# A change to a kernel

A Trainium2 kernel in raw Bass. Each change is traced through the code before it is run; then its result is given, and at the end why.

## The inputs

From the reference program:

~~~python
D_MODEL = 1024
BATCH = 1
SEQ = 512
DEPTH = 2
DEC_BATCH = 8
DEC_SEQ = 1
PAST_LEN = 256
PAGE_SIZE = 128
N_SSD_LAYERS = DEPTH // 2
N_ATTN_LAYERS = DEPTH - N_SSD_LAYERS
SSD_EXPAND = 2
SSD_D_INNER = SSD_EXPAND * D_MODEL
SSD_HEAD_DIM = 64
SSD_N_HEADS = SSD_D_INNER // SSD_HEAD_DIM
SSD_N_GROUPS = 4
SSD_HEADS_PER_GROUP = SSD_N_HEADS // SSD_N_GROUPS
SSD_D_STATE = 128
SSD_D_CONV = 4
SSD_CHUNK = 128
SSD_GN = SSD_N_GROUPS * SSD_D_STATE
SSD_CONV_DIM = SSD_D_INNER + 2 * SSD_GN
SSD_IN_DIM = SSD_D_INNER + SSD_CONV_DIM + SSD_N_HEADS
ATTN_N_HEADS = 8
ATTN_HEAD_DIM = D_MODEL // ATTN_N_HEADS // 2
ATTN_V_DIM = 2 * ATTN_HEAD_DIM
ATTN_QK_DIM = ATTN_N_HEADS * 2 * ATTN_HEAD_DIM
ATTN_VO_DIM = ATTN_N_HEADS * ATTN_V_DIM
ROT_DIM = ATTN_HEAD_DIM // 4
ROPE_THETA = 500000.0
Q_BLOCK = 128
D_FF = 4 * D_MODEL
RMS_EPS = 1e-6
kernel_name = 'yoco_mamba2_diffattn_decode_step'
~~~

The reference program's inputs, by name, type and shape:

~~~text
x_prompt: float32 [1, 512, 1024]
x_sample: float32 [8, 1, 1024]
state_ssm: float32 [1, 8, 32, 64, 128]
state_conv: float32 [1, 8, 3, 3072]
cache_k: float32 [20, 128, 8, 128]
cache_v: float32 [20, 128, 8, 128]
page_table: int32 [8, 2]
ssd_norm_pre: float32 [1, 1024]
ssd_norm_post: float32 [1, 1024]
ssd_w_in: float32 [1, 1024, 5152]
ssd_conv_w: float32 [1, 4, 3072]
ssd_conv_b: float32 [1, 3072]
ssd_dt_bias: float32 [1, 32]
ssd_a_log: float32 [1, 32]
ssd_d: float32 [1, 32]
ssd_gate_norm: float32 [1, 2048]
ssd_w_out: float32 [1, 2048, 1024]
mlp_norm_pre: float32 [2, 1024]
mlp_norm_post: float32 [2, 1024]
mlp_w_up: float32 [2, 1024, 4096]
mlp_w_down: float32 [2, 4096, 1024]
kv_norm: float32 [1024]
w_kv: float32 [1024, 2048]
attn_norm_pre: float32 [1, 1024]
attn_norm_post: float32 [1, 1024]
attn_w_q: float32 [1, 1024, 1024]
attn_lambda_q1: float32 [1, 64]
attn_lambda_k1: float32 [1, 64]
attn_lambda_q2: float32 [1, 64]
attn_lambda_k2: float32 [1, 64]
attn_subln: float32 [1, 128]
attn_w_o: float32 [1, 1024, 1024]
~~~

## The kernel

This version passes the check below. Parts that the changes do not touch are left out, as marked.

~~~python
import math
from contextlib import ExitStack
import concourse.bass as bass
from concourse import mybir
F32 = mybir.dt.float32
F32R = mybir.dt.float32r
I32 = mybir.dt.int32
ACT = mybir.ActivationFunctionType
ALU = mybir.AluOpType
AXX = mybir.AxisListType.X
P = 128
D = 1024
SEQ = 512
NB = 8
T = SEQ + NB
HALF = T // 2
KT = D // P
NH_SSD, NG, NCH = 32, 4, 4
NPAIR = NH_SSD // 2
HG = NH_SSD // NG
NCONV = 24
AH = 8
PAGES = 2
FF = 4096 // P
EPS = 1e-6
LAM_INIT = 0.8 - 0.6 * math.exp(-0.3)
QK_SCALE = 64.0 ** -0.5
PV = {}
# ... lines 29 to 34 left out
NPV = _at
C_ID, C_ONE, C_UP, C_SL, C_MASK, C_PERM = range(6)
GEMMS = [("xbc", 24, 1), ("z", 16, 1), ("out", 8, 2),
# ... lines 38 to 46 left out
NBLK = _b
BLOCKS = {n: k for n, _, k in GEMMS}
RAW, SPL = 4, 2
def build(nc, wblk, wdt, x_t, pvec, consts, rope, ssm_in, conv_in, kcache, vcache, ptab,
# ... lines 51 to 53 left out
    def at(name, shape, offset, dt=F32):
        return nc.alloc_sbuf_tensor_at(name, shape, dt, offset=base + offset)
    def sem(name):
        return ctx.enter_context(nc.semaphore(name))
    O_H, O_A, O_HID, O_Y, O_F = 0, 16640, 49920, 116480, 149760
    O_RAW, O_SPL, O_SM = 166400, 182784, 199168
# ... lines 60 to 62 left out
    hH = at("hidH", [P, 16, T], O_HID, F32R)
    hL = at("hidL", [P, 16, T], O_HID + 33280, F32R)
# ... lines 65 to 70 left out
    cst = at("cst", [P, 6, P], O_SM)
# ... lines 72 to 77 left out
    misc = at("misc", [P, 160], o + 6240)
# ... lines 79 to 128 left out
    qT = at("qT", [P, AH, T], O_Y + 16640)
# ... lines 130 to 135 left out
    ktile = at("ktile", [P, 4, AH, P], O_A + 16640)
    vtile = at("vtile", [P, 4, AH, P], O_HID + 33280)
    a0 = O_A
    rt1 = at("rt1", [P, T], O_HID + 54080)
    rt2 = at("rt2", [P, T], O_HID + 56160)
    qz = at("qz", [P, AH, NB, 2], a0)
    kz = at("kz", [P, AH, NB, 2], a0 + 512)
    sT = at("sT", [P, PAGES, P], a0 + 1024)
    sE = at("sE", [P, 257], a0 + 2048)
    satt = at("satt", [P, PAGES, 64], a0 + 3104)
    snb = at("snb", [P, 64], a0 + 3616)
    cmb = at("cmb", [P, 64], a0 + 3872)
    ov = at("ov", [P, 64], a0 + 4128)
    osq = at("osq", [P, 2, T], a0 + 4416)
    orr = at("orr", [P, 2, T], a0 + 8576)
    onm = at("onm", [P, KT, T], O_F)
    GP = [ctx.enter_context(nc.psum_tensor(f"GP{i}", [P, 2, 512], F32)) for i in range(2)]
    WP = [ctx.enter_context(nc.psum_tensor(f"WP{i}", [P, 2, 512], F32)) for i in range(2)]
    G = [GP[i // 2][:, i % 2, :] for i in range(4)]
    W = [WP[i // 2][:, i % 2, :] for i in range(4)]
    def cc(i):
        return cst[:, i, :]
    def pc(name, i=0, n=1):
        a = PV[name][0] + i
        return pv[:, a:a + n]
    HV = (slice(0, HALF), slice(HALF, T))
# ... lines 162 to 195 left out
        "score_mm", "score_max", "probs_exp", "att_ready", "att_transposed", "attT_ready", "av_mm", "o_ready"))
    lm_s, lm_mm, lm_e, lm_r = sem("lam_prod"), sem("lam_mm"), sem("lam_exp"), sem("lam_ready")
    pt_in = sem("ptab_in")
    kp_in = [sem(f"kpage_in{i}") for i in range(4)]
    vp_in = [sem(f"vpage_in{i}") for i in range(4)]
    kz_s = sem("kz_ready")
    qz_s, ss_mm, st_s, s2_mm, s2_s, sx_s, cm_s, sa_mm, sa_s, sv_mm, os_s = (sem(n) for n in (
        "qz_ready", "page_scores", "sT_ready", "score_rows", "row_max", "row_exp", "comb_ready", "satt_mm",
        "satt_ready", "page_av", "o_sample"))
    on_mm, or_s, ox_s, ohi, olo, cf_s, p1_s = (sem(n) for n in (
        "o_mm", "o_r", "o_normed", "o_hi", "o_lo", "coefs_ready", "map1_scaled"))
    oq = [sem("o_sq_even"), sem("o_sq_odd")]
    st_out, fin_out, kv_out, y_out = sem("conv_rows_out"), sem("final_state_out"), sem("kv_out"), sem("y_out")
    hs_out = [sem("hs_out0"), sem("hs_out1")]
    block = ctx.enter_context(nc.Block())
    class Own:
        def __init__(self, eng, s):
            self.eng, self.s, self.n = eng, s, 0
        def __call__(self, ins):
            self.n += 1
            ins.then_inc(self.s, 1)
            self.eng.wait_ge(self.s, self.n)
    def sub_norm(h, rsqrt):
        sc = nc.scalar
        sc.wait_ge(on_mm, h + 1)
        if h >= 2:
            sc.wait_ge(ox_s, h - 1)
        rsqrt(orr[:, h % 2, :], GP[h % 2], P, or_s)
    def gate_sums(m):
        return 3 * (m // 4) + m % 4 if m >= 0 else 0
    def gn_place(q):
        return (g_n[0], q // 3 + 1) if q % 3 == 0 else (g_n[1], q - q // 3)
    def gate_sq(sc, m):
        sc.wait_ge(z_g, m + 1)
        if m % 4 == 0:
            sc.activation(gs[:, m // 4, :], yT[:, m, :], ACT.Square).then_inc(z_sq, 1)
        else:
            if gate_sums(m - 2) > 0:
                sc.wait_ge(z_gs, gate_sums(m - 2))
            sc.activation(zq[:, m % 2, :], yT[:, m, :], ACT.Square).then_inc(z_sq, 1)
    def gate_sum(v, own, m):
        if m % 4:
            v.wait_ge(z_sq, m + 1)
            if gate_sums(m - 1):
                v.wait_ge(z_gs, gate_sums(m - 1))
            v.tensor_tensor(gs[:, m // 4, :], gs[:, m // 4, :], zq[:, m % 2, :], ALU.add).then_inc(z_gs, 1)
    dtb = dtt[:, :].rearrange("p (c h) -> p c h", c=NCH)
    deb = dex[:, 1, :].rearrange("p (c h) -> p c h", c=NCH)
    cdb = dex[:, 0, :].rearrange("p (c h) -> p c h", c=NCH)
    def hb(src, c, g):
        return src[:, c, g * HG:(g + 1) * HG].unsqueeze(2).broadcast_to([P, HG, 64])
    def r8(ap):
        return ap.rearrange("p (h e) -> p h e", h=HG)
    @block.sync
    def _(sp):
# ... lines 251 to 262 left out
        def stream(a, b):
            with sp.Fori(a // RAW, b // RAW) as i:
                for s in range(RAW):
                    sp.wait_ge(w_lo, i * RAW + (s + 1 - RAW))
                    sp.dma_start(raw[:, s, :], wblk[bass.ds(i * RAW + s, 1), :, :].rearrange("o p n -> p (o n)")
                                 ).then_inc(raw_in[s], 16)
# ... lines 269 to 295 left out
        def page(n, cache, dst, s):
            idx = sp.value_load(ptile[0:1, n:n + 1], min_val=0, max_val=cache.shape[0] - 1)
            sp.dma_start(dst[:, n % 4, :, :].rearrange("p h k -> p (h k)"),
                         cache[bass.ds(idx, 1), :, :].rearrange("o p n -> p (o n)")).then_inc(s[n % 4], 16)
# ... lines 300 to 304 left out
        for m in range(8 + RAW):
            b = vb + m
            sp.wait_ge(w_lo, b + 1 - RAW)
            sp.dma_start(raw[:, b % RAW, :], wblk[b, :, :]).then_inc(raw_in[b % RAW], 16)
            for n in range(4 + 2 * (m - 4), 6 + 2 * (m - 4)):
                if 4 <= n < NB * PAGES:
                    sp.wait_ge(ss_mm, n - 3)
                    page(n, kcache, ktile, kp_in)
        sp.wait_ge(blk, BLOCK0["o"])
        for n in range(NB * PAGES):
            if n >= 4:
                sp.wait_ge(sv_mm, n - 3)
            page(n, vcache, vtile, vp_in)
            if n == 3:
                sp.wait_ge(kq_s, 16)
                sp.dma_start(kt_out, kT[:, :, :]).then_inc(kv_out, 16)
            elif n == 7:
                sp.wait_ge(taken, TILE0["v"] + AH)
# ... lines 323 to 334 left out
    def _(pool):
        def split(i, s, first):
            d = s % SPL
            pool.wait_ge(raw_in[s], i * 16 + 16)
            if not (first and s < SPL):
                pool.wait_ge(blk, i * RAW + (s + 1 - SPL))
            pool.tensor_tensor(wH[:, d, :].rearrange("p (k n) -> p k n", k=8),
                               raw[:, s, :].rearrange("p (k n) -> p k n", k=8),
                               cst[:, C_ONE:C_ONE + 1, :].broadcast_to([P, 8, P]), ALU.mult).then_inc(w_hi, 1)
            pool.wait_ge(w_hi, i * RAW + (s + 1))
            pool.tensor_tensor(wL[:, d, :], raw[:, s, :], wH[:, d, :].bitcast(F32), ALU.subtract).then_inc(w_lo, 1)
        pool.wait_ge(in_one, 16)
        def stream(a, b):
            while a < b and (a % RAW or a == 0 or b - a < RAW):
                n = min(RAW, b) if a == 0 else 1
                for j in range(n):
                    split((a + j) // RAW, (a + j) % RAW, a == 0)
                a += n
            m = (b - a) // RAW
            if m > 1:
                with pool.Fori(a // RAW, a // RAW + m) as i:
                    for s in range(RAW):
                        split(i, s, False)
                a += m * RAW
            for j in range(a, b):
                split(j // RAW, j % RAW, False)
        def scale_output(p):
            pool.wait_ge(rp_s, p + 1)
            for m in range(KT):
                pool.tensor_tensor(fT[:, m, :], fT[:, m, :], rpost[:, :], ALU.mult).then_inc(fr_s, 1)
        stream(0, SPL)
        pool.wait_ge(r0, 1)
        pool.wait_ge(hg_s, KT)
        for t in range(1, KT, 2):
            pool.tensor_tensor(sq8[:, t, :], fT[:, t, :], rpre[:, :], ALU.mult).then_inc(ax[1], 1)
        stream(SPL, BLOCK0["z"] + SPL)
        def masked_adt(k):
            if k >= 2:
                pool.wait_ge(sg_mm, k - 1)
            for dst, src in ((uH, adH), (uL, adL)):
                pool.tensor_tensor(dst[:, k % 2, :].rearrange("p (c l) -> p c l", c=NCH),
                                   cst[:, C_UP:C_UP + 1, :].broadcast_to([P, NCH, P]),
                                   src[:, :].bitcast(F32).rearrange("p (c h) -> p c h", c=NCH)[:, :, k:k + 1]
                                   .broadcast_to([P, NCH, P]), ALU.mult).then_inc(ua_s, 1)
        pool.wait_ge(in_par, 32)
        pool.wait_ge(adt_s, 1)
        pool.wait_ge(dex_s, 1)
        for g in range(NG):
            masked_adt(8 * g)
            masked_adt(8 * g + 1)
            for c in range(NCH):
                pool.wait_ge(xd_s, g * NCH + c + 1)
                pool.tensor_tensor(r8(xde[:, c, :]), r8(xdt[:, c, :]), hb(deb, c, g), ALU.mult).then_inc(xe_s, 1)
            for k in range(8 * g + 2, 8 * g + 8):
                masked_adt(k)
# ... lines 390 to 392 left out
        for q in range(NPAIR):
            if q % 3:
                pool.wait_ge(g_r, q // 4 + 1)
                pool.tensor_tensor(yT[:, q, :], yT[:, q, :], rg[:, q // 4, :], ALU.mult).then_inc(g_n[1], 1)
        for p, nxt in enumerate(("up0a", "q", "up1a")):
            stream(at_, BLOCK0[nxt] + SPL)
            at_ = BLOCK0[nxt] + SPL
            scale_output(p)
            if p == 1:
                stream(at_, BLOCK0["o"] + SPL)
                at_ = BLOCK0["o"] + SPL
                pool.wait_ge(o_s, AH * NCH)
                pool.wait_ge(os_s, 1)
                for h in range(1, AH, 2):
                    if h >= 2:
                        pool.wait_ge(on_mm, h - 1)
                    pool.tensor_tensor(osq[:, 1, :], oT[:, h, :], oT[:, h, :], ALU.mult).then_inc(oq[1], 1)
        stream(at_, NBLK)
        scale_output(3)
    @block.tensor
    def _(pe):
        def three(out, lh, ll, rh, rl, first, last):
            pe.matmul(out, lh, rh, start=first, stop=False)
            pe.matmul(out, lh, rl, start=False, stop=False)
            return pe.matmul(out, ll, rh, start=False, stop=last)
        def tile(name, m, b, inH, inL, wait_taken, each_k=None):
            nk = BLOCKS[name]
            par = m[1]
            if wait_taken:
                pe.wait_ge(taken, m[0] - 1)
            for kb in range(nk):
# ... lines 424 to 434 left out
                ins.then_inc(blk, 1)
        def gemm(name, inH, inL, after=None, each_k=None, tiles=None, inside=None):
            n = dict((a, b) for a, b, _ in GEMMS)[name]
            nk, m0, b0 = BLOCKS[name], TILE0[name], BLOCK0[name]
            def one(m, hook=None):
                tile(name, (m0 + m, (m0 + m) % 2), (b0 + m * nk, b0 + m * nk), inH, inL, m0 + m >= 2, hook)
            if after is not None:
                for m in range(n):
                    one(m, each_k if m == 0 else inside and (lambda k, m=m: inside(m, k)))
                    after(m)
                return
            a, e = tiles or (0, n)
            if a == 0:
                one(0, each_k)
                one(1)
                a = 2
            with pe.Fori(a // 2, e // 2) as i:
                for u in range(2):
                    tile(name, (i * 2 + (m0 + u), (m0 + u) % 2), (i * (2 * nk) + (b0 + u * nk), b0 + u * nk),
                         inH, inL, True)
# ... lines 455 to 566 left out
        def group_sum(g):
            pe.wait_ge(z_gs, 3 * (g + 1))
            if g == 0:
                pe.wait_ge(bc_s, 16)
            elif g >= 2:
                pe.wait_ge(g_r, g - 1)
            for h in range(2):
                ins = pe.matmul(W[2 * (g % 2) + h][:, 0:HALF], cc(C_ONE), gs[:, g, HV[h]], start=True, stop=True)
            ins.then_inc(g_mm, 1)
        def z_next(m):
            if m < 15:
                z_after(m + 1)
            if m == 14:
                group_sum(0)
                group_sum(1)
        gemm("z", aH, aL, after=z_next)
        for g in range(2, NG):
            group_sum(g)
        gemm("out", hH, hL, each_k=lambda k: pe.wait_ge(g_lo, k + 1))
        def post_sum(p):
            pe.wait_ge(accf, 8 * p + 8)
            for h in range(2):
                ins = pe.matmul(W[h][:, 0:HALF], cc(C_ONE), acc[:, HV[h]], start=True, stop=True)
            ins.then_inc(ps_mm, 1)
        def next_k(p):
            def each(k):
                pe.wait_ge(sqh, 8 * p + k + 1)
                for h in range(2):
                    ins = pe.matmul(W[2 + h][:, 0:HALF], cc(C_ONE), sqt[:, k % 2, HV[h]], start=k == 0, stop=k == 7)
                ins.then_inc(pr_mm, 1)
                pe.wait_ge(alo, KT + 8 * p + k + 1)
            return each
        def mlp(l):
            for v, s in enumerate("ab"):
                gemm(f"up{l}{s}", aH, aL, each_k=next_k(2 * l) if v == 0 else None)
                gemm(f"down{l}{s}", hH, hL, each_k=lambda k: pe.wait_ge(u_lo, 32 * l + 16 * v + k + 1))
        post_sum(0)
        mlp(0)
        post_sum(1)
        def rotate(n):
            src = qT if n < 8 else kT
            pe.wait_ge(taken, TILE0["q"] + (n // 8 + 1) * 8)
            if n:
                pe.wait_ge(kq_s, n)
            for h in range(2):
                ins = pe.matmul(W[h][:, 0:HALF], cc(C_PERM), src[:, n % 8, HV[h]], start=True, stop=True)
            ins.then_inc(rt_mm, 1)
        def page_scores(b, k):
            if b == k == 0:
                pe.wait_ge(qz_s, 1)
            pg = k // 4
            n = PAGES * b + pg
            if k % 4 == 0:
                pe.wait_ge(kp_in[n % 4], 16 * (n // 4 + 1))
            for h in (2 * k % AH, 2 * k % AH + 1):
                c = pg * P + (h * NB + b) * 2
                ins = pe.matmul(W[2][:, c:c + 2], ktile[:, n % 4, h, :], qz[:, h, b, :], start=True, stop=True)
            if k % 4 == 3:
                ins.then_inc(ss_mm, 1)
        def v_transpose(h):
            pe.wait_ge(taken, TILE0["v"] + h + 1)
            if h:
                pe.wait_ge(vk_s, h)
            else:
                pe.wait_ge(lm_e, 1)
            for c in range(NCH):
                ins = pe.transpose(W[3][:, c * P:(c + 1) * P], vT[:, h, c * P:(c + 1) * P], cc(C_ID))
            ins.then_inc(vt_mm, 1)
        gemm("q", aH, aL, each_k=next_k(1))
        pe.wait_ge(r_s, 2)
        pe.wait_ge(lm_s, 1)
        pe.matmul(W[3][:, 0:2], cc(C_ONE), misc[:, 0:2], start=True, stop=True).then_inc(lm_mm, 1)
        gemm("k", hH, hL, after=rotate, each_k=lambda k: pe.wait_ge(qlo, k + 1))
        def v_after(m):
            rotate(8 + m)
            if m:
                v_transpose(m - 1)
        gemm("v", hH, hL, after=v_after, each_k=lambda k: page_scores(0, k), inside=page_scores)
        v_transpose(AH - 1)
        def scores(n):
            h, i = divmod(n, NCH)
            w = (i + 1) * P
            if i == 0:
                pe.wait_ge(kq_s, AH + h + 1)
            if n >= 2:
                pe.wait_ge(ex_s, 2 * (n - 1))
            for j in range(2):
                ins = pe.matmul(G[2 * (n % 2) + j][:, 0:w], qT[64 * j:64 * j + 64, h, i * P:(i + 1) * P],
                                kT[64 * j:64 * j + 64, h, 0:w], start=True, stop=True)
            ins.then_inc(sc_mm, 1)
        def turn(n):
            pe.wait_ge(att_s, n + 1)
            if n >= 2:
                pe.wait_ge(at_s, n - 1)
            for kb in range(n % NCH + 1):
                ins = pe.transpose(W[n % 2][:, kb * P:(kb + 1) * P], pr[:, n % 4, 0, kb * P:(kb + 1) * P], cc(C_ID))
            ins.then_inc(at_mm, 1)
        def values(n):
            h, i = divmod(n, NCH)
            pe.wait_ge(at_s, n + 1)
            if n:
                pe.wait_ge(o_s, n)
            for kb in range(i + 1):
                ins = pe.matmul(W[2][:, 0:P], vtok[:, kb, h * P:(h + 1) * P], attT[:, n % 4, kb * P:(kb + 1) * P],
                                start=kb == 0, stop=kb == i)
            ins.then_inc(av_mm, 1)
        def page_value(n):
            p, h = divmod(n, AH)
            b, pg = divmod(p, PAGES)
            if n == 0:
                pe.wait_ge(sa_s, 1)
            if h == 0:
                pe.wait_ge(vp_in[p % 4], 16 * (p // 4 + 1))
            c = h * NB + b
            ins = pe.matmul(W[3][:, pg * 64 + c:pg * 64 + c + 1], vtile[:, p % 4, h, :], satt[:, pg, c:c + 1],
                            start=True, stop=True)
            if h == AH - 1:
                ins.then_inc(sv_mm, 1)
        scores(0)
        scores(1)
        pe.wait_ge(st_s, 1)
        pe.wait_ge(kz_s, 2)
        pe.wait_ge(vk_s, AH)
        for pg in range(PAGES):
            pe.transpose(W[3][:, pg * P:(pg + 1) * P], sT[:, pg, :], cc(C_ID))
        pe.matmul(W[3][:, 256:257], kz[:, :, :, :].rearrange("p h b j -> p (h b j)"), cst[:, C_ONE, 0:1],
                  start=True, stop=True).then_inc(s2_mm, 1)
        for n in range(AH * NCH + 4):
            if 2 <= n < AH * NCH:
                scores(n)
            if n == 1:
                pe.wait_ge(cm_s, 1)
                for pg in range(PAGES):
                    pe.matmul(W[3][:, 256 + pg * 64:320 + pg * 64], sE[:, pg * P:(pg + 1) * P], cmb[:, :],
                              start=True, stop=True)
                pe.matmul(W[3][:, 384:448], sE[:, 256:257].broadcast_to([P, P]), cmb[:, :], start=True, stop=True
                          ).then_inc(sa_mm, 1)
            q = 4 * (n - 2) if 2 <= n < AH * NCH + 2 else None
            if q is not None:
                page_value(q)
            if 3 <= n < AH * NCH + 3:
                turn(n - 3)
            if q is not None:
                page_value(q + 1)
                page_value(q + 2)
            if n >= 4:
                values(n - 4)
            if q is not None:
                page_value(q + 3)
        for h in range(AH):
            pe.wait_ge(oq[h % 2], h // 2 + 1)
            if h >= 2:
                pe.wait_ge(or_s, h - 1)
            for v in range(2):
                ins = pe.matmul(GP[h % 2][:, v, 0:HALF], cc(C_ONE), osq[:, h % 2, HV[v]], start=True, stop=True)
            ins.then_inc(on_mm, 1)
        gemm("o", aH, aL, each_k=lambda k: pe.wait_ge(olo, k + 1))
        post_sum(2)
        mlp(1)
        post_sum(3)
    @block.scalar
    def _(sc):
        own = Own(sc, act)
        A = sc.activation
        def rsqrt(dst, banks, n, signal):
            own(A(dst.rearrange("p (v t) -> p v t", v=2), banks[:, :, 0:HALF], ACT.Ln, scale=1.0 / n,
                  bias=misc[:, 8:9]))
            A(dst, dst, ACT.Exp, scale=-0.5).then_inc(signal, 1)
        LN_EXP = "natural_log_exp_and_others"
# ... lines 736 to 742 left out
        for t in range(KT):
            sc.wait_ge(ax[t % 2], t // 2 + 1)
            A(aH[:, t, :], sq8[:, t, :], ACT.Copy).then_inc(ahi, 1)
        A(ea[:, :], pv[:, PV["a_log"][0]:PV["a_col"][1]], ACT.Exp)
        def silu_tile(m):
            sc.wait_ge(cv, m + 1)
            dst = bcT[:, m, 0:SEQ] if m < 8 else yT[:, m - 8, 0:SEQ]
            A(dst, cacc[:, m % 2, :], ACT.Silu).then_inc(sil, 1)
# ... lines 751 to 793 left out
        def rows(dst, j, g):
            for hf in range(2):
                A(dst[:, 4 * hf:4 * hf + 4, :].rearrange("p b n -> p (b n)"), W[2 * j + hf][:, :],
                  ACT.Copy).then_inc(bc_s, 1)
# ... lines 798 to 846 left out
        def boundary(p, gpre, own_f):
# ... lines 848 to 870 left out
            if p == 1:
                for m in range(KT):
                    A(hH[:, m, :], hT[:, m, :], ACT.Copy, scale=pc("kv", m)).then_inc(qhi, 1)
            sc.wait_ge(pr_mm, 8 * p + 8)
            rsqrt(rpre[:, :], WP[1], D, r_s)
# ... lines 876 to 890 left out
        def hidden_hi(n, m):
            sc.wait_ge(u_sq, n + 1)
            A(hH[:, m, :], rsq[:, m % 2, :], ACT.Copy).then_inc(u_hi, 1)
        boundary(0, "mlp_pre0", True)
        mlp(0)
        boundary(1, "attn_pre", False)
        for n in range(16):
            nm, dst = ("q", qT) if n < 8 else ("k", kT)
            if n == 8:
                sc.wait_ge(lm_mm, 1)
                A(misc[:, 2:4], W[3][:, 0:2], ACT.Exp).then_inc(lm_e, 1)
            m = n % 8
            gb = 2 * ((TILE0[nm] + m) % 2)
            sc.wait_ge(blk, BLOCK0[nm] + m + 1)
            A(dst[:, m, HV[0]], G[gb][:, 0:HALF], ACT.Copy)
            A(dst[:, m, HV[1]], G[gb + 1][:, 0:HALF], ACT.Copy).then_inc(taken, 1)
        def vtok_copy(h):
            sc.wait_ge(vt_mm, h + 1)
            A(vtok[:, :, h * P:(h + 1) * P], W[3][:, :].rearrange("p (c n) -> p c n", c=NCH), ACT.Copy
              ).then_inc(vk_s, 1)
        for h in range(AH - 1):
            vtok_copy(h)
        sc.wait_ge(ss_mm, NB * PAGES)
        A(sT[:, :, :].rearrange("p g c -> p (g c)"), W[2][:, 0:2 * P], ACT.Copy).then_inc(st_s, 1)
        vtok_copy(AH - 1)
        sc.wait_ge(s2_s, 1)
        A(sE[:, :], W[3][:, 0:257], ACT.Exp, scale=QK_SCALE, bias=misc[:, 41:42], accum_out=misc[:, 42:43]
          ).then_inc(sx_s, 1)
        def exps(n):
            w = (n % NCH + 1) * P
            sc.wait_ge(mx_s, n + 1)
            if n >= 4:
                sc.wait_ge(at_mm, n - 3)
            for j in range(2):
                A(pr[:, n % 4, j, 0:w], G[2 * (n % 2) + j][:, 0:w], ACT.Exp, scale=QK_SCALE,
                  bias=misc[:, 20 + 2 * (n % 2) + j:21 + 2 * (n % 2) + j],
                  accum_out=misc[:, 30 + 2 * (n % 2) + j:31 + 2 * (n % 2) + j]).then_inc(ex_s, 1)
        def second_map(n):
            w, c = (n % NCH + 1) * P, 34 + 2 * (n % 2)
            sc.wait_ge(cf_s, n + 1)
            A(pr[:, n % 4, 1, 0:w], pr[:, n % 4, 1, 0:w], ACT.Copy, scale=misc[:, c + 1:c + 2]).then_inc(p1_s, 1)
        def attT_copy(n):
            w = (n % NCH + 1) * P
            sc.wait_ge(at_mm, n + 1)
            if n >= 4:
                sc.wait_ge(av_mm, n - 3)
            A(attT[:, n % 4, 0:w], W[n % 2][:, 0:w], ACT.Copy).then_inc(at_s, 1)
        def take_o(n):
            h, i = divmod(n, NCH)
            sc.wait_ge(av_mm, n + 1)
            A(oT[:, h, i * P:(i + 1) * P], W[2][:, 0:P], ACT.Copy).then_inc(o_s, 1)
        for n in range(AH * NCH + 5):
            if n >= 5:
# ... lines 944 to 946 left out
            if n == 1:
                sc.wait_ge(sa_mm, 1)
                A(satt[:, :, :].rearrange("p g c -> p (g c)"), W[3][:, 256:384], ACT.Copy)
                A(snb[:, :], W[3][:, 384:448], ACT.Copy).then_inc(sa_s, 1)
            if 1 <= n <= AH * NCH:
                second_map(n - 1)
# ... lines 953 to 956 left out
        for h in range(AH):
            sc.wait_ge(ox_s, h + 1)
            if h == 0:
                sc.wait_ge(or_s, AH)
                sc.wait_ge(ox_s, AH)
            A(aH[:, h, :], onm[:, h, :], ACT.Copy).then_inc(ohi, 1)
        boundary(2, "mlp_pre1", True)
        mlp(1)
        boundary(3, None, False)
    @block.vector
    def _(v):
        own = Own(v, dve)
        TT, STT, TS = v.tensor_tensor, v.scalar_tensor_tensor, v.tensor_scalar
        own(v.memset(misc[:, 8:9], EPS))
        own(v.memset(misc[:, 9:10], 1.0))
        v.wait_ge(in_pv, 16)
        for t in range(KT):
            v.wait_ge(in_x[t // 2], 16)
            TS(fT[:, t, :], hT[:, t, :], pc("ssd_pre", t), None, ALU.mult).then_inc(hg_s, 1)
        v.wait_ge(in_par, 32)
        own(v.tensor_copy(wdh[:, :, :], wdr[:, :, :]))
        TT(wdl[:, :, :], wdr[:, :, :], wdh[:, :, :].bitcast(F32), ALU.subtract).then_inc(wd_s, 1)
# ... lines 979 to 982 left out
        def first_x(t):
            TT(sq8[:, t, :], fT[:, t, :], rpre[:, :], ALU.mult).then_inc(ax[0], 1)
        def first_lo(t):
            v.wait_ge(ahi, t + 1)
            TT(aL[:, t, :], sq8[:, t, :], aH[:, t, :].bitcast(F32), ALU.subtract).then_inc(alo, 1)
# ... lines 988 to 998 left out
        for m in range(NCONV):
# ... lines 1000 to 1004 left out
            elif m == 7:
                v.wait_ge(dt_l, 1)
                STT(dts[:, :], dtu[:, :], 0.0, dtl[:, :], ALU.max, ALU.add).then_inc(dt_s, 1)
            elif m == 11:
                v.wait_ge(dt_tr, 1)
# ... lines 1010 to 1028 left out
        def sample_conv():
            v.wait_ge(cs_in, 16)
            v.wait_ge(taken, NCONV)
            for k in range(4):
                ins = TT(xsm[:, :, :, k], xs4[:, :, :, k],
                         pc("conv_w", 24 * k, 24).unsqueeze(2).broadcast_to([P, NCONV, NB]), ALU.mult)
                own(ins)
            own(v.tensor_reduce(xsc[:, :, :], xsm[:, :, :, :], AXX, ALU.add))
            TT(xsc[:, :, :], xsc[:, :, :], pc("conv_b", 0, 24).unsqueeze(2).broadcast_to([P, NCONV, NB]), ALU.add
               ).then_inc(scv, 1)
        def ssd_out(n):
            v.wait_ge(eb_s, n + 1)
            v.wait_ge(yo_mm, n + 1)
            own(TT(ebc[:, n % 2, P:SEQ], G[2 + n % 2][:, P:SEQ], ebc[:, n % 2, P:SEQ], ALU.mult))
            own(STT(yT[:, n, 0:SEQ], yT[:, n, 0:SEQ], pc("d", n), G[n % 2][:, :], ALU.mult, ALU.add))
            TT(yT[:, n, P:SEQ], yT[:, n, P:SEQ], ebc[:, n % 2, P:SEQ], ALU.add).then_inc(y_s, 1)
# ... lines 1045 to 1054 left out
            def decayed_cb(k):
                v.wait_ge(sg_s, k + 1)
                TT(dec[:, k % 4, :], dec[:, k % 4, :], cbm[:, :, :].rearrange("p c l -> p (c l)"), ALU.mult
                   ).then_inc(md_s, 1)
# ... lines 1059 to 1099 left out
        def gate_lo(q):
            v.wait_ge(g_hi, q + 1)
            STT(hL[:, q, :], yT[:, q, :], pc("gate", q), hH[:, q, :].bitcast(F32), ALU.mult, ALU.subtract
                ).then_inc(g_lo, 1)
# ... lines 1104 to 1109 left out
        def add_sq(m, first, sem_in, sem_out, base_):
            v.wait_ge(sem_in, base_ + m + 1)
            if m == 0:
                v.tensor_copy(acc[:, :], sqt[:, 0, :]).then_inc(sem_out, 1)
            else:
                v.wait_ge(sem_out, base_ + m)
                TT(acc[:, :], acc[:, :], sqt[:, m % 2, :], ALU.add).then_inc(sem_out, 1)
# ... lines 1117 to 1120 left out
            def lows(m):
                v.wait_ge(ahi, KT + 8 * p + m + 1)
                STT(aL[:, m, :], hT[:, m, :], pc(gpre, m), aH[:, m, :].bitcast(F32), ALU.mult, ALU.subtract
                    ).then_inc(alo, 1)
# ... lines 1125 to 1136 left out
        def mlp(l):
            v.wait_ge(r_s, 2 * l + 1)
            own(TT(r2[:, :], rpre[:, :], rpre[:, :], ALU.mult))
            def hidden_lo(n, m):
                v.wait_ge(u_hi, n + 1)
                TT(hL[:, m, :], rsq[:, m % 2, :], hH[:, m, :].bitcast(F32), ALU.subtract).then_inc(u_lo, 1)
            p = 1 + 2 * l
            for w, s in enumerate("ab"):
# ... lines 1145 to 1155 left out
                for m in range(KT):
# ... lines 1157 to 1163 left out
                    else:
                        own(TT(fT[:, m, HV[0]], fT[:, m, HV[0]], G[gb][:, 0:HALF], ALU.add))
                        TT(fT[:, m, HV[1]], fT[:, m, HV[1]], G[gb + 1][:, 0:HALF], ALU.add).then_inc(taken, 1)
                        v.wait_ge(taken, TILE0[name] + m + 1)
                        TT(fT[:, m, :], fT[:, m, :], r2[:, :], ALU.mult).then_inc(f_s, 1)
# ... lines 1169 to 1174 left out
        boundary(1, "mlp_post0", "attn_pre", False)
        v.memset(misc[:, 0:2], 0.0).then_inc(lm_r, 1)
        v.wait_ge(lm_r, 1)
        lam = PV["lam"][0]
        for j in range(2):
            ins = TT(misc[:, j:j + 1], pv[:, lam + 2 * j:lam + 2 * j + 1], pv[:, lam + 2 * j + 1:lam + 2 * j + 2],
                     ALU.mult)
            own(ins) if j == 0 else ins.then_inc(lm_s, 1)
        v.wait_ge(r_s, 2)
        v.wait_ge(rp_in, 16)
        for j in range(2):
            own(TT(ropt[:, j, :], ropt[:, j, :], rpre[:, :], ALU.mult))
        def rope_tile(n):
            x = (qT if n < 8 else kT)[:, n % 8, :]
            v.wait_ge(rt_mm, n + 1)
            own(TT(rt1[:, :], x, ropt[:, 0, :], ALU.mult))
            own(TT(rt2[:, :].rearrange("p (v t) -> p v t", v=2), WP[0][:, :, 0:HALF],
                   ropt[:, 1, :].rearrange("p (v t) -> p v t", v=2), ALU.mult))
            TT(x, rt1[:, :], rt2[:, :], ALU.add).then_inc(kq_s, 1)
            v.wait_ge(kq_s, n + 1)
        for n in range(AH):
            rope_tile(n)
        for j in range(2):
            ins = TS(qz[:, :, :, j], qT[:, :, SEQ:T], pc("jsel", j), None, ALU.mult)
            own(ins) if j == 0 else ins.then_inc(qz_s, 1)
        v.wait_ge(lm_e, 1)
        own(v.memset(misc[:, 4:5], 1.0))
        own(TT(misc[:, 5:6], misc[:, 3:4], misc[:, 2:3], ALU.subtract))
        own(TS(misc[:, 5:6], misc[:, 5:6], -LAM_INIT, None, ALU.add))
        for m in range(AH):
            v.wait_ge(blk, BLOCK0["v"] + m + 1)
            v.wait_ge(taken, TILE0["v"] + m)
            TT(vT[:, m, :].rearrange("p (v t) -> p v t", v=2), GP[(TILE0["v"] + m) % 2][:, :, 0:HALF],
               rpre[:, :].rearrange("p (v t) -> p v t", v=2), ALU.mult).then_inc(taken, 1)
            rope_tile(8 + m)
        v.wait_ge(qz_s, 1)
        for j in range(2):
            TT(kz[:, :, :, j], qz[:, :, :, j], kT[:, :, SEQ:T], ALU.mult).then_inc(kz_s, 1)
        v.wait_ge(s2_mm, 1)
        own(v.tensor_reduce(misc[:, 40:41], W[3][:, 0:257], AXX, ALU.max))
        TS(misc[:, 41:42], misc[:, 40:41], -QK_SCALE, None, ALU.mult).then_inc(s2_s, 1)
        v.wait_ge(sx_s, 1)
        own(v.reciprocal(misc[:, 43:44], misc[:, 42:43]))
        own(STT(misc[:, 44:45], pc("rowj", 1), misc[:, 5:6], pc("rowj", 0), ALU.mult, ALU.add))
        TS(cmb[:, :], pc("pairsel", 0, 64), misc[:, 44:45], misc[:, 43:44], ALU.mult, ALU.mult).then_inc(cm_s, 1)
        def maxima(n):
            i, w, g = n % NCH, (n % NCH + 1) * P, GP[n % 2]
            v.wait_ge(sc_mm, n + 1)
            own(TT(g[:, :, i * P:w], g[:, :, i * P:w], cst[:, C_MASK:C_MASK + 1, :].broadcast_to([P, 2, P]), ALU.add))
            own(v.tensor_reduce(misc[:, 24 + 2 * (n % 2):26 + 2 * (n % 2)], g[:, :, 0:w], AXX, ALU.max))
            TS(misc[:, 20 + 2 * (n % 2):22 + 2 * (n % 2)], misc[:, 24 + 2 * (n % 2):26 + 2 * (n % 2)], -QK_SCALE, None,
               ALU.mult).then_inc(mx_s, 1)
        def coefs(n):
            c = 34 + 2 * (n % 2)
            v.wait_ge(ex_s, 2 * n + 2)
            if n >= 2:
                v.wait_ge(att_s, n - 1)
            own(v.reciprocal(misc[:, c:c + 2], misc[:, c - 4:c - 2]))
            TT(misc[:, c:c + 2], misc[:, c:c + 2], misc[:, 4:6], ALU.mult).then_inc(cf_s, 1)
        def combine(n):
            w, c = (n % NCH + 1) * P, 34 + 2 * (n % 2)
            v.wait_ge(p1_s, n + 1)
            STT(pr[:, n % 4, 0, 0:w], pr[:, n % 4, 0, 0:w], misc[:, c:c + 1], pr[:, n % 4, 1, 0:w],
                ALU.mult, ALU.add).then_inc(att_s, 1)
        for n in range(AH * NCH + 2):
            if n < AH * NCH:
                maxima(n)
            if 1 <= n <= AH * NCH:
                coefs(n - 1)
            if n >= 2:
                combine(n - 2)
        v.wait_ge(sv_mm, NB * PAGES)
        own(TT(ov[:, :].rearrange("p (h b) -> p h b", h=AH), snb[:, :].rearrange("p (h b) -> p h b", h=AH),
               vT[:, :, SEQ:T], ALU.mult))
        own(TT(ov[:, :], ov[:, :], W[3][:, 0:64], ALU.add))
        TT(oT[:, :, SEQ:T], ov[:, :].rearrange("p (h b) -> p h b", h=AH),
           W[3][:, 64:128].rearrange("p (h b) -> p h b", h=AH), ALU.add).then_inc(os_s, 1)
        own(TS(misc[:, 46:47], pc("subln"), 1.0 - LAM_INIT, None, ALU.mult))
        def square(h):
            if h >= 2:
                v.wait_ge(on_mm, h - 1)
            TT(osq[:, 0, :], oT[:, h, :], oT[:, h, :], ALU.mult).then_inc(oq[0], 1)
        v.wait_ge(o_s, AH * NCH)
        v.wait_ge(os_s, 1)
        square(0)
        v.wait_ge(kv_out, 32)
        for h in range(AH):
            v.wait_ge(or_s, h + 1)
            if h % 2 == 0 and h + 2 < AH:
                square(h + 2)
            STT(onm[:, h, :], oT[:, h, :], misc[:, 46:47], orr[:, h % 2, :], ALU.mult, ALU.mult).then_inc(ox_s, 1)
        for h in range(AH):
            v.wait_ge(ohi, h + 1)
# ... lines 1268 to 1272 left out
def kernel(**inputs):
# ... lines 1274 to 1277 left out
    def blocks(w):
        k, n = w.shape
        return w.reshape(k // 1024, 8, P, n // P, P).transpose(3, 0, 2, 1, 4).reshape(-1, P, 1024)
# ... lines 1281 to 1283 left out
    def mlp(l):
        up, down = f["mlp_w_up"][l], f["mlp_w_down"][l]
        return [up[:, :2048], down[:2048], up[:, 2048:], down[2048:]]
# ... lines 1287 to 1290 left out
    def cols(v):
        return v.reshape(-1, P).T
    def conv_order(a):
        return np.concatenate([a[16:24], a[0:16]])
# ... lines 1295 to 1329 left out
    for h in (0, 8, 64, 72):
        rope[h:h + 8, 0] = np.cos(ang)
        rope[h:h + 8, 1] = np.sin(ang)
    ssm_in = f["state_ssm"][0].reshape(NB, NPAIR, P, P).transpose(1, 2, 0, 3)
    conv_in = conv_order(f["state_conv"][0].reshape(NB, 3, 24, P).transpose(2, 3, 0, 1)).transpose(1, 0, 2, 3)
    npg = f["cache_k"].shape[0]
    kcache = f["cache_k"].transpose(0, 3, 2, 1).reshape(npg, P, 1024)
    vcache = f["cache_v"].reshape(npg, P, 1024)
    ins = {"wblk": wblk, "wdt": wdt, "x_t": x_t, "pvec": pvec, "consts": consts, "rope": rope, "ssm_in": ssm_in,
           "conv_in": conv_in, "kcache": kcache, "vcache": vcache, "ptab": f["page_table"].reshape(1, -1)}
    outs = {"y_t": (P, KT, T), "pssm": (P, NG, 512), "pconv": (P, NCONV, 3), "kt_out": (P, AH, T), "vt_out": (P, AH, T),
            "sssm": (NPAIR, P, NB, P), "sconv": (P, NCONV, NB, 3)}
    nc = bacc.Bacc("TRN2", target_bir_lowering=False, num_devices=1)
    ins = {k: np.ascontiguousarray(a) for k, a in ins.items()}
    args = [nc.dram_tensor(k, a.shape, mybir.dt.from_np(a.dtype), kind="ExternalInput").ap() for k, a in ins.items()]
    args += [nc.dram_tensor(k, sh, F32, kind="ExternalOutput").ap() for k, sh in outs.items()]
    build(nc, *args)
    o = run_bass_kernel_spmd(nc, [ins], core_ids=[0]).results[0]
    def tokens(a):
        a = a.transpose(2, 1, 0)
        return a[:SEQ].reshape(1, SEQ, -1), a[SEQ:].reshape(NB, 1, -1)
    def unconv(a):
        return np.concatenate([a[8:24], a[0:8]])
# ... lines 1353 to 1361 left out
~~~

## The check

Each version is built for the chip and then run in the instruction-level simulator with its race detector on. The run must end, and the outputs must be finite and agree with the reference within bounds. A version can fail by a data race, a semaphore race, a deadlock, NaN or inf, wrong values, a read of memory that it has not written, or a refusal by the build. The simulator fills memory that was never written with NaN and refuses most reads of bytes that still belong to an earlier tile. The race detector takes semaphore waits and drains, with what follows from them, as order. Queue order serves between TensorE's matmuls and transposes, except in the row-tile case below; on another engine it does not order a compute instruction's write after an earlier compute instruction's read, whatever the distance. It also counts as data races, when nothing orders them, two engines on one PSUM bank and 32-partition quadrant, reads included; two matmuls from different row tiles of one tiling mode into one bank and quadrant; and two Pool instructions in which different Q7 cores both read or both write the same 16 partitions, the cores being counted from each operand's start partition. A wait on an engine's compute instruction covers its earlier compute instructions. Most reads of SBUF or PSUM bytes last written under another tensor's name are refused, padding included.

## Change 1, to the kernel above

~~~diff
--- before.py
+++ after.py
@@ -145,7 +145,10 @@
     satt = at("satt", [P, PAGES, 64], a0 + 3104)
     snb = at("snb", [P, 64], a0 + 3616)
     cmb = at("cmb", [P, 64], a0 + 3872)
-    ov = at("ov", [P, 64], a0 + 4128)
+    ov = at("ov", [P, 64], a0 + 1024)
+    kq = at("kq", [P, AH * P], a0 + 4128)
+    qb = at("qb", [P, 2, AH * P], a0 + 8224)
+    vrow = at("vrow", [P, 4 * P], a0 + 12736)
     osq = at("osq", [P, 2, T], a0 + 4416)
     orr = at("orr", [P, 2, T], a0 + 8576)
     onm = at("onm", [P, KT, T], O_F)
@@ -199,11 +202,12 @@
     kp_in = [sem(f"kpage_in{i}") for i in range(4)]
     vp_in = [sem(f"vpage_in{i}") for i in range(4)]
     kz_s = sem("kz_ready")
-    qz_s, ss_mm, st_s, s2_mm, s2_s, sx_s, cm_s, sa_mm, sa_s, sv_mm, os_s = (sem(n) for n in (
-        "qz_ready", "page_scores", "sT_ready", "score_rows", "row_max", "row_exp", "comb_ready", "satt_mm",
-        "satt_ready", "page_av", "o_sample"))
+    qz_s, ss_s, qb_mm, qb_s, s2_mm, s2_s, sx_s, cm_s, sa_mm, sa_s, sv_mm, pv_s, vr_s, vr_mm, os_s = (sem(n) for n in (
+        "qz_ready", "page_scores", "query_mm", "query_spread", "score_rows", "row_max", "row_exp", "comb_ready", "satt_mm",
+        "satt_ready", "page_av", "page_weighted", "value_rows", "value_columns", "o_sample"))
     on_mm, or_s, ox_s, ohi, olo, cf_s, p1_s = (sem(n) for n in (
         "o_mm", "o_r", "o_normed", "o_hi", "o_lo", "coefs_ready", "map1_scaled"))
+    pw_s = sem("page_products")
     oq = [sem("o_sq_even"), sem("o_sq_odd")]
     st_out, fin_out, kv_out, y_out = sem("conv_rows_out"), sem("final_state_out"), sem("kv_out"), sem("y_out")
     hs_out = [sem("hs_out0"), sem("hs_out1")]
@@ -308,12 +312,12 @@
             sp.dma_start(raw[:, b % RAW, :], wblk[b, :, :]).then_inc(raw_in[b % RAW], 16)
             for n in range(4 + 2 * (m - 4), 6 + 2 * (m - 4)):
                 if 4 <= n < NB * PAGES:
-                    sp.wait_ge(ss_mm, n - 3)
+                    sp.wait_ge(ss_s, n - 3)
                     page(n, kcache, ktile, kp_in)
         sp.wait_ge(blk, BLOCK0["o"])
         for n in range(NB * PAGES):
             if n >= 4:
-                sp.wait_ge(sv_mm, n - 3)
+                sp.wait_ge(sv_mm, n // PAGES - 1)
             page(n, vcache, vtile, vp_in)
             if n == 3:
                 sp.wait_ge(kq_s, 16)
@@ -401,6 +405,15 @@
             if p == 1:
                 stream(at_, BLOCK0["o"] + SPL)
                 at_ = BLOCK0["o"] + SPL
+                pool.wait_ge(sa_s, 1)
+                for b in range(NB):
+                    one, two = vtile[:, 2 * b % 4, :, :], vtile[:, (2 * b + 1) % 4, :, :]
+                    for pg, x in enumerate((one, two)):
+                        pool.wait_ge(vp_in[(2 * b + pg) % 4], 16 * (b // 2 + 1))
+                        pool.tensor_tensor(x, x, satt[:, pg, :].rearrange("p (h b) -> p h b", h=AH)[:, :, b:b + 1]
+                                           .broadcast_to([P, AH, P]), ALU.mult).then_inc(pw_s, 1)
+                    pool.wait_ge(pw_s, 2 * b + 2)
+                    pool.tensor_tensor(one, one, two, ALU.add).then_inc(pv_s, 1)
                 pool.wait_ge(o_s, AH * NCH)
                 pool.wait_ge(os_s, 1)
                 for h in range(1, AH, 2):
@@ -611,18 +624,19 @@
             for h in range(2):
                 ins = pe.matmul(W[h][:, 0:HALF], cc(C_PERM), src[:, n % 8, HV[h]], start=True, stop=True)
             ins.then_inc(rt_mm, 1)
-        def page_scores(b, k):
-            if b == k == 0:
+        def query(b, k):
+            if k % 4 < 3:
+                return
+            hf = k // 4
+            if b == hf == 0:
                 pe.wait_ge(qz_s, 1)
-            pg = k // 4
-            n = PAGES * b + pg
-            if k % 4 == 0:
-                pe.wait_ge(kp_in[n % 4], 16 * (n // 4 + 1))
-            for h in (2 * k % AH, 2 * k % AH + 1):
-                c = pg * P + (h * NB + b) * 2
-                ins = pe.matmul(W[2][:, c:c + 2], ktile[:, n % 4, h, :], qz[:, h, b, :], start=True, stop=True)
-            if k % 4 == 3:
-                ins.then_inc(ss_mm, 1)
+            else:
+                pe.wait_ge(qb_s, 2 * b + hf)
+            for h in range(4):
+                ins = pe.matmul(W[2][:, h * P:(h + 1) * P],
+                                qT[:, 4 * hf + h, SEQ + b:SEQ + b + 1].broadcast_to([P, P]), cc(C_ID),
+                                start=True, stop=True)
+            ins.then_inc(qb_mm, 1)
         def v_transpose(h):
             pe.wait_ge(taken, TILE0["v"] + h + 1)
             if h:
@@ -641,7 +655,7 @@
             rotate(8 + m)
             if m:
                 v_transpose(m - 1)
-        gemm("v", hH, hL, after=v_after, each_k=lambda k: page_scores(0, k), inside=page_scores)
+        gemm("v", hH, hL, after=v_after, each_k=lambda k: query(0, k), inside=query)
         v_transpose(AH - 1)
         def scores(n):
             h, i = divmod(n, NCH)
@@ -670,21 +684,16 @@
                 ins = pe.matmul(W[2][:, 0:P], vtok[:, kb, h * P:(h + 1) * P], attT[:, n % 4, kb * P:(kb + 1) * P],
                                 start=kb == 0, stop=kb == i)
             ins.then_inc(av_mm, 1)
-        def page_value(n):
-            p, h = divmod(n, AH)
-            b, pg = divmod(p, PAGES)
-            if n == 0:
-                pe.wait_ge(sa_s, 1)
-            if h == 0:
-                pe.wait_ge(vp_in[p % 4], 16 * (p // 4 + 1))
-            c = h * NB + b
-            ins = pe.matmul(W[3][:, pg * 64 + c:pg * 64 + c + 1], vtile[:, p % 4, h, :], satt[:, pg, c:c + 1],
-                            start=True, stop=True)
-            if h == AH - 1:
-                ins.then_inc(sv_mm, 1)
+        def page_values(b):
+            pe.wait_ge(pv_s, b + 1)
+            for hf in range(2):
+                ins = pe.matmul(W[3][64 * hf:64 * hf + NB, :], misc[:, 67 - b:75 - b],
+                                vtile[:, 2 * b % 4, 4 * hf:4 * hf + 4, :].rearrange("p h k -> p (h k)"),
+                                start=b == 0, stop=b == NB - 1)
+            ins.then_inc(sv_mm, 1)
         scores(0)
         scores(1)
-        pe.wait_ge(st_s, 1)
+        pe.wait_ge(ss_s, NB * PAGES)
         pe.wait_ge(kz_s, 2)
         pe.wait_ge(vk_s, AH)
         for pg in range(PAGES):
@@ -701,18 +710,18 @@
                               start=True, stop=True)
                 pe.matmul(W[3][:, 384:448], sE[:, 256:257].broadcast_to([P, P]), cmb[:, :], start=True, stop=True
                           ).then_inc(sa_mm, 1)
-            q = 4 * (n - 2) if 2 <= n < AH * NCH + 2 else None
-            if q is not None:
-                page_value(q)
             if 3 <= n < AH * NCH + 3:
                 turn(n - 3)
-            if q is not None:
-                page_value(q + 1)
-                page_value(q + 2)
             if n >= 4:
                 values(n - 4)
-            if q is not None:
-                page_value(q + 3)
+            if n >= 6 and (n - 6) % 4 == 0:
+                page_values((n - 6) // 4)
+        pe.wait_ge(vr_s, 2)
+        for h in range(AH):
+            a = 64 * (h // 4)
+            ins = pe.transpose(W[3][:, h * NB:(h + 1) * NB], vrow[a:a + NB, h % 4 * P:(h % 4 + 1) * P],
+                               cst[a:a + NB, C_ID, a:a + NB])
+        ins.then_inc(vr_mm, 1)
         for h in range(AH):
             pe.wait_ge(oq[h % 2], h // 2 + 1)
             if h >= 2:
@@ -908,10 +917,14 @@
             sc.wait_ge(vt_mm, h + 1)
             A(vtok[:, :, h * P:(h + 1) * P], W[3][:, :].rearrange("p (c n) -> p c n", c=NCH), ACT.Copy
               ).then_inc(vk_s, 1)
-        for h in range(AH - 1):
-            vtok_copy(h)
-        sc.wait_ge(ss_mm, NB * PAGES)
-        A(sT[:, :, :].rearrange("p g c -> p (g c)"), W[2][:, 0:2 * P], ACT.Copy).then_inc(st_s, 1)
+        for b in range(NB):
+            for hf in range(2):
+                sc.wait_ge(qb_mm, 2 * b + hf + 1)
+                if b >= 2:
+                    sc.wait_ge(ss_s, PAGES * (b - 1))
+                A(qb[:, b % 2, 4 * hf * P:4 * (hf + 1) * P], W[2][:, :], ACT.Copy).then_inc(qb_s, 1)
+            if b:
+                vtok_copy(b - 1)
         vtok_copy(AH - 1)
         sc.wait_ge(s2_s, 1)
         A(sE[:, :], W[3][:, 0:257], ACT.Exp, scale=QK_SCALE, bias=misc[:, 41:42], accum_out=misc[:, 42:43]
@@ -969,6 +982,8 @@
         TT, STT, TS = v.tensor_tensor, v.scalar_tensor_tensor, v.tensor_scalar
         own(v.memset(misc[:, 8:9], EPS))
         own(v.memset(misc[:, 9:10], 1.0))
+        own(v.memset(misc[:, 60:75], 0.0))
+        own(v.memset(misc[:, 67:68], 1.0))
         v.wait_ge(in_pv, 16)
         for t in range(KT):
             v.wait_ge(in_x[t // 2], 16)
@@ -1192,6 +1207,16 @@
                    ropt[:, 1, :].rearrange("p (v t) -> p v t", v=2), ALU.mult))
             TT(x, rt1[:, :], rt2[:, :], ALU.add).then_inc(kq_s, 1)
             v.wait_ge(kq_s, n + 1)
+        def page_scores(b):
+            v.wait_ge(qb_s, 2 * b + 2)
+            for pg in range(PAGES):
+                n = PAGES * b + pg
+                v.wait_ge(kp_in[n % 4], 16 * (n // 4 + 1))
+                if n:
+                    v.wait_ge(ss_s, n)
+                own(TT(kq[:, :], ktile[:, n % 4, :, :].rearrange("p h k -> p (h k)"), qb[:, b % 2, :], ALU.mult))
+                v.tensor_reduce(sT[:, pg, :].rearrange("p (h b j) -> p h b j", h=AH, b=NB)[:, :, b, :],
+                                kq[:, :].rearrange("p (h j e) -> p h j e", h=AH, j=2), AXX, ALU.add).then_inc(ss_s, 1)
         for n in range(AH):
             rope_tile(n)
         for j in range(2):
@@ -1207,6 +1232,7 @@
             TT(vT[:, m, :].rearrange("p (v t) -> p v t", v=2), GP[(TILE0["v"] + m) % 2][:, :, 0:HALF],
                rpre[:, :].rearrange("p (v t) -> p v t", v=2), ALU.mult).then_inc(taken, 1)
             rope_tile(8 + m)
+            page_scores(m)
         v.wait_ge(qz_s, 1)
         for j in range(2):
             TT(kz[:, :, :, j], qz[:, :, :, j], kT[:, :, SEQ:T], ALU.mult).then_inc(kz_s, 1)
@@ -1243,12 +1269,14 @@
                 coefs(n - 1)
             if n >= 2:
                 combine(n - 2)
-        v.wait_ge(sv_mm, NB * PAGES)
+        v.wait_ge(sv_mm, NB)
+        for a in (0, 64):
+            v.tensor_copy(vrow[a:a + NB, :], W[3][a:a + NB, :]).then_inc(vr_s, 1)
         own(TT(ov[:, :].rearrange("p (h b) -> p h b", h=AH), snb[:, :].rearrange("p (h b) -> p h b", h=AH),
                vT[:, :, SEQ:T], ALU.mult))
-        own(TT(ov[:, :], ov[:, :], W[3][:, 0:64], ALU.add))
+        v.wait_ge(vr_mm, 1)
         TT(oT[:, :, SEQ:T], ov[:, :].rearrange("p (h b) -> p h b", h=AH),
-           W[3][:, 64:128].rearrange("p (h b) -> p h b", h=AH), ALU.add).then_inc(os_s, 1)
+           W[3][:, 0:64].rearrange("p (h b) -> p h b", h=AH), ALU.add).then_inc(os_s, 1)
         own(TS(misc[:, 46:47], pc("subln"), 1.0 - LAM_INIT, None, ALU.mult))
         def square(h):
             if h >= 2:
@@ -1333,7 +1361,7 @@
     ssm_in = f["state_ssm"][0].reshape(NB, NPAIR, P, P).transpose(1, 2, 0, 3)
     conv_in = conv_order(f["state_conv"][0].reshape(NB, 3, 24, P).transpose(2, 3, 0, 1)).transpose(1, 0, 2, 3)
     npg = f["cache_k"].shape[0]
-    kcache = f["cache_k"].transpose(0, 3, 2, 1).reshape(npg, P, 1024)
+    kcache = f["cache_k"].reshape(npg, P, 1024)
     vcache = f["cache_v"].reshape(npg, P, 1024)
     ins = {"wblk": wblk, "wdt": wdt, "x_t": x_t, "pvec": pvec, "consts": consts, "rope": rope, "ssm_in": ssm_in,
            "conv_in": conv_in, "kcache": kcache, "vcache": vcache, "ptab": f["page_table"].reshape(1, -1)}
~~~

### Trace

1. The diff in order.
 - Layout: `ov` moves to a0+1024; new `kq` (4128..8224), `qb` (8224..16416), `vrow` (12736..14784).
 - Semaphores: `ss_mm`, `st_s` go; `ss_s`, `qb_mm`, `qb_s`, `pv_s`, `vr_s`, `vr_mm`, `pw_s` come.
 - SP: K pages wait on `ss_s`; V pages wait on `sv_mm` ≥ n // 2 - 1.
 - Pool: products of `vtile` and `satt` in place, then a sum of two pages.
 - PE: `query` into W[2]; `page_values` into W[3] rows 0..7 and 64..71; transposes of `vrow` into W[3].
 - ACT: copies W[2] to `qb`, interleaved with `vtok_copy`.
 - DVE: `misc[:, 60:75]` set, `page_scores` writes `sT`, W[3] copied to `vrow`, a new final sum.
 - Host: `kcache` is no longer transposed.

2. Does the new layout collide? a0 is O_A, and `ktile` starts at a0+16640; `qb` ends at 16416, below it. `kq` overlaps `osq` (4416..8576), and `qb` overlaps `orr` and `vrow`. The last `kq` and `qb` reads are in page_scores(7); PE waits `ss_s` 16 and signals `s2_mm`, on which DVE waits before it writes `osq` or `vrow`. ACT waits `s2_s`, which follows. `ov` covers the first part of `sT`, whose last readers are the transposes ahead of `s2_mm`. Each of these names is written before its own reads, and these waits order the overlaps.

3. Are the scores the same numbers? `ktile` is now [token, h, d]. `query(b, hf)` multiplies a broadcast column of `qT` by the identity: out[m, n] = q[n] in every row. At k=3 it covers heads 0..3, at k=7 heads 4..7. `kq` is k times q; its view `(h j e)` has e = 64, reduced to [P, 8, 2] in `sT` viewed as `(h b j)` at b. The removed column was `(h * NB + b) * 2` plus j, the same place. The values agree.

4. Does the W[2] hand-off hold? query(0, 0) waits `qz_s`; query(0, 1) waits `qb_s` 1; query(3, 0) waits 6; query(7, 1) waits 15. Each is the number of earlier ACT copies. ACT waits `qb_mm` 2b+hf+1. At b=2 it waits `ss_s` 2, the end of page_scores(0), before reusing `qb` slot 0; at b=7 it waits 12, the end of page_scores(5). The earlier reader of W[2], the `rsqrt` of WP[1], is behind PE's `r_s` wait. No reuse is early.

5. Can the v phase lock? DVE runs vT(m), rope_tile(8+m), page_scores(m), which needs `qb_s` 2m+2. PE gives query(m) inside v tile m, before rotate(8+m). ACT does both copies of b, then vtok_copy(b-1), whose transpose follows tile b. PE's v_transpose(m-1) needs `vk_s` m-1, signalled after ACT's trip m-1. SP at m=4 waits `ss_s` 1 and 2 for pages 4 and 5, needing only tile 0; at m=9 it waits 11 and 12, needing tile 5, whose block is already issued. The chain always runs forward. The body of `tile` is left out, so the hook's exact place is not guessed at.

6. DVE neighbours: `own` orders the `kq` write before the reduce, and `v.wait_ge(ss_s, n)` orders the reduce before the next write. Page n replaces slot n % 4 after `ss_s` n-3, when page n-4 is reduced. PE reads `sT` after `ss_s` 16. Those edges are complete.

7. Pool and V pages. Page 2b+pg lies in slot (2b+pg) % 4 and its count is b // 2 + 1, equal to p // 4 + 1. `pw_s` 2b+2 precedes the add. Page 4 waits `sv_mm` 1, page 15 waits `sv_mm` 6; `sv_mm` b+1 follows `pv_s` b+1, so both slots of b are free. All Pool operands are SBUF and start at partition 0, so each Q7 core keeps its own partitions. `satt` is waited for by `sa_s`.

8. `page_values(b)`: column b' of `misc[:, 67 - b:75 - b]` is 1 only for b' = b, so row b gets the token sum. b=0 starts, b=7 stops, and the last trip is n=34 of a loop reaching 35. No other W[3] matmul comes between. The two halves write quadrants 0 and 2 with K = 128: different column tiles of one row extent, and each `start` clears only its own quadrant, as the PSUM page of the Trainium skill states. The accumulation stands. Whether left-out lines use `misc` columns 60..74 cannot be seen.

9. The `vrow` transposes. DVE copies W[3] rows 0..7 and 64..71 after `sv_mm` 8, then signals `vr_s` 2. PE then runs:
 `pe.transpose(W[3][:, h * NB:(h + 1) * NB], vrow[a:a + NB, ...], cst[a:a + NB, C_ID, a:a + NB])` with `a = 64 * (h // 4)`.
 The identity corner at (a, a) is I8, so the values are right. Which array rows are used? For h = 0..3 the operands start at partition 0 with K = 8; for h = 4..7 at partition 64 with K = 8. The TensorE page of the Trainium skill says the row tile comes from where the operands start in SBUF. So the first four are in the row tile at 0 and the last four in the one at 64, of one tiling mode.

10. Where do they write? Each output is [128, 8], all four quadrants, in columns 0..63 of W[3], one bank. Is anything between h=3 and h=4? The loop has no wait; the only increment is `vr_mm` after h=7. Disjoint columns do not help: the PSUM page of the Trainium skill says matmuls of different row tiles into one bank and quadrant collide, and that software must synchronise them. The check excepts row tiles from queue order. By contrast `scores`, which also uses partitions 0..63 and 64..127, sends its two halves to two banks, `G[2 * (n % 2) + j]`. Nothing closes this suspicion.

11. The final sum: DVE waits `vr_mm` 1 before reading `W[3][:, 0:64]`, and `ov` is ordered by `own`. PE's wait for `vr_s` 2 does not lock, since DVE's copies need only `sv_mm` 8, which PE has already issued.

12. Weighing: layouts, page slots, counts and score values close. What remains is the pair h=3 and h=4 in W[3], row tiles 0 and 64, same bank and all quadrants, with no semaphore between them. It does not depend on schedule. The forecast is a data race on a PSUM bank, reported at these transposes; the remaining risk to it is that the detector might treat the transposes otherwise.

Verdict before the run: it fails with a data race (chance of passing: 10 in 100).

### Result

The version failed with a data race.

~~~text
PsumBankConflict: PSUM bank conflict (core 0): PE WRITE(WP1) and the earlier PE WRITE(WP1) both use PSUM bank 7, partitions 0-31, and nothing orders them: the earlier instruction is PE instruction #7917 and engine PE is only synchronized with PE instructions through #7909. PSUM collision: two Tensor Engine matmuls from different row tiles (stationary operands at SBUF partitions 0 and 64, tiling mode 32x128) write the same PSUM bank quadrant (partitions 0-127 and 0-127) without ordering. The PE array runs different row tiles of one tiling mode concurrently; on trn2 this is NRT error 1004 (PSUM_COLLISION) at 4 or more fp32 columns per matmul and silently wrong sums at 1-2 columns.
Prior Instruction I-7274 :  PE Matmult out=[dt.float32@WP1_set+536:[[1024, 128], [1, 8]]] in=[dt.float32@cst_60_set:[[768, 8], [1, 8]], dt.float32@vrow_135_set+384:[[512, 8], [1, 128]]] start_tensor_calc=True stop_tensor_calc=True is_transpose=True tile_size=(32, 128) tile_position=(0, 0) 
Current Instruction I-7275 :  PE Matmult out=[dt.float32@WP1_set+544:[[1024, 128], [1, 8]]] in=[dt.float32@cst_60_set+49216:[[768, 8], [1, 8]], dt.float32@vrow_135_set+32768:[[512, 8], [1, 128]]] start_tensor_calc=True stop_tensor_calc=True is_transpose=True tile_size=(32, 128) tile_position=(64, 0) 
~~~

## Trying a fix

Steps 9, 10 and 12 found it: I-7274 is the h = 3 transpose (position (0, 0), WP1 offset 536) and I-7275 the h = 4 one ((64, 0), offset 544), both in bank 7. A wait between them must cover the h = 3 write.

~~~diff
--- before.py
+++ after.py
@@ -722,5 +722,8 @@
             ins = pe.transpose(W[3][:, h * NB:(h + 1) * NB], vrow[a:a + NB, h % 4 * P:(h % 4 + 1) * P],
                                cst[a:a + NB, C_ID, a:a + NB])
-        ins.then_inc(vr_mm, 1)
+            if h % 4 == 3:
+                ins.then_inc(vr_mm, 1)
+            if h == 3:
+                pe.wait_ge(vr_mm, 1)
         for h in range(AH):
             pe.wait_ge(oq[h % 2], h // 2 + 1)
@@ -1275,5 +1278,5 @@
         own(TT(ov[:, :].rearrange("p (h b) -> p h b", h=AH), snb[:, :].rearrange("p (h b) -> p h b", h=AH),
                vT[:, :, SEQ:T], ALU.mult))
-        v.wait_ge(vr_mm, 1)
+        v.wait_ge(vr_mm, 2)
         TT(oT[:, :, SEQ:T], ov[:, :].rearrange("p (h b) -> p h b", h=AH),
            W[3][:, 0:64].rearrange("p (h b) -> p h b", h=AH), ALU.add).then_inc(os_s, 1)
~~~

The h = 3 transpose raises `vr_mm` to 1, and PE waits for that before h = 4, which covers all four transposes of the first row tile. The h = 7 transpose raises it to 2, the count DVE now needs before reading W[3]. PE waits only on its own earlier instruction, so no lock arises. What remains is a fault that the stop hid, such as a left-out use of `misc` columns 60 to 74. Chance of passing: 88 in 100.

The patched version passed the check.

The run confirms the two edits together: the conflict is gone and no further fault was reported. Neither hunk ran alone, and the patched version was not run on a chip. The patch cures the fault by real order. It gives up the overlap of the two row tiles in these eight transposes. Sending heads 4..7 to another bank, as `scores` does with its halves, would keep it, but that was not tried.

## Why change 1 failed

The deciding rule stands in the message and in the Trainium skill's PSUM page: different row tiles of one tiling mode may not write one bank and quadrant together, and software must order them. Before the change the printed matmuls and transposes into `W[3]` read operands that span all 128 partitions, in one row extent, so queue order served. The fault would matter on a chip: each transpose writes 8 fp32 columns, and error 1004 comes from 4 up.

The trace in hindsight. Steps 9 and 10 decided it: they derived the row tiles from `a` and found no wait at the change of tile. Both steps hold.

Step 5 left the place of the hook inside `tile` open, and step 8 left open whether unseen lines use `misc` columns 60..74. The patched version leaves both untouched and passes, so under this check neither fails; nor do the page hand-offs of steps 4 to 7. The caveat in step 12, that the detector might treat transposes otherwise, is settled: the message shows `is_transpose=True` and counts the transpose as a matmul.

To carry over. When a change adds matmuls or transposes whose operands span fewer than 128 partitions, compare the operands' start partitions: two that fall in different row tiles of one tiling mode and write one PSUM bank and quadrant must be ordered by a semaphore wait or a drain, directly or by what follows from one, even on one queue and in disjoint columns.
